# FFN pipeline: second PSUM pair for feature block 1, and the last block and closing token tiles done by halves in a new order

A Trainium2 kernel in raw Bass, reviewed for correctness before it was run.

## The reference

~~~python
import jax, jax.numpy as jnp
from jax import lax
import numpy as np
D_MODEL = 1024
BATCH = 1
SEQ = 1024
DEPTH = 1
CHUNK = 64
MIX_WIDTH = D_MODEL
CONV_WIDTH = MIX_WIDTH // 2
CONV_KERNEL = 31
HGRN_WIDTH = MIX_WIDTH - CONV_WIDTH
HGRN_HEAD_DIM = 128
HGRN_HEADS = HGRN_WIDTH // HGRN_HEAD_DIM
IN_WIDTH = 2 * CONV_WIDTH + 4 * HGRN_WIDTH
D_FF = -(-8 * D_MODEL // (3 * 256)) * 256
N_MOD = 6
EPS = 1e-6
kernel_name = "hymba_conformer_hgrn2_adaln_block"
def rms_norm(x, g):
    xf = x.astype(jnp.float32)
    y = xf * lax.rsqrt(jnp.mean(xf * xf, axis=-1, keepdims=True) + EPS)
    return (y * g.astype(jnp.float32)).astype(x.dtype)
def layer_norm(x, g, b):
    xf = x.astype(jnp.float32)
    mu = jnp.mean(xf, axis=-1, keepdims=True)
    var = jnp.mean(jnp.square(xf - mu), axis=-1, keepdims=True)
    y = (xf - mu) * lax.rsqrt(var + EPS)
    return (y * g.astype(jnp.float32) + b.astype(jnp.float32)).astype(x.dtype)
def conformer_conv(val, gate, w, b, ln_g, ln_b):
    u = val * jax.nn.sigmoid(gate)
    y = lax.conv_general_dilated(
        u, w[:, None, :].astype(u.dtype), window_strides=(1,),
        padding=[(CONV_KERNEL - 1, 0)],
        dimension_numbers=('NWC', 'WIO', 'NWC'),
        feature_group_count=u.shape[-1]) + b.astype(u.dtype)
    return jax.nn.silu(layer_norm(y, ln_g, ln_b))
def hgrn2(q_raw, f_raw, i_raw, g_raw, lb, norm_g):
    B, S, _ = q_raw.shape
    n_chunks = S // CHUNK
    f32 = jnp.float32
    q = jax.nn.silu(q_raw.astype(f32))
    z = f_raw.astype(f32)
    lb = lb.astype(f32)
    log_f = jnp.logaddexp(jnp.log(lb), jnp.log1p(-lb) + jax.nn.log_sigmoid(z))
    k = (1.0 - lb) * jax.nn.sigmoid(-z)
    v = i_raw.astype(f32)
    def to_chunks(t):
        return t.reshape(B, n_chunks, CHUNK, HGRN_HEADS, HGRN_HEAD_DIM).transpose(1, 0, 3, 2, 4)
    qc, kc, vc = to_chunks(q), to_chunks(k), to_chunks(v)
    bc = jnp.cumsum(to_chunks(log_f), axis=3)
    mask = jnp.tril(jnp.ones((CHUNK, CHUNK), dtype=bool))[:, :, None]
    def step(state, inp):
        q_, k_, v_, b_ = inp
        rel = jnp.where(mask, b_[:, :, :, None, :] - b_[:, :, None, :, :], -jnp.inf)
        scores = jnp.einsum('bhtsk,bhsk->bhts', jnp.exp(rel) * q_[:, :, :, None, :], k_)
        o = (jnp.einsum('bhts,bhsv->bhtv', scores, v_)
             + jnp.einsum('bhtk,bhkv->bhtv', q_ * jnp.exp(b_), state))
        b_end = b_[:, :, -1:, :]
        state = (jnp.exp(b_end[:, :, 0, :])[..., None] * state
                 + jnp.einsum('bhsk,bhsv->bhkv', k_ * jnp.exp(b_end - b_), v_))
        return state, o
    s0 = jnp.zeros((B, HGRN_HEADS, HGRN_HEAD_DIM, HGRN_HEAD_DIM), f32)
    _, o = lax.scan(step, s0, (qc, kc, vc, bc))
    o = o.transpose(1, 0, 3, 2, 4).reshape(B, S, HGRN_HEADS, HGRN_HEAD_DIM)
    o = rms_norm(o, norm_g).reshape(B, S, HGRN_WIDTH)
    return (o * jax.nn.silu(g_raw.astype(f32))).astype(q_raw.dtype)
def setup_inputs(seed: int = 0) -> dict:
    key = jax.random.key(seed)
    ks = jax.random.split(key, 20)
    nrm = lambda k, shape, s: jax.random.normal(k, shape, jnp.float32) * s
    gain = lambda k, shape: 1.0 + nrm(k, shape, 0.05)
    return {
        "x": nrm(ks[0], (BATCH, SEQ, D_MODEL), 1.0),
        "c": nrm(ks[1], (BATCH, D_MODEL), 1.0),
        "w_ada": nrm(ks[2], (DEPTH, D_MODEL, N_MOD * D_MODEL), D_MODEL ** -0.5),
        "b_ada": nrm(ks[3], (DEPTH, N_MOD * D_MODEL), 0.02),
        "g_pre_mix": gain(ks[4], (DEPTH, D_MODEL)),
        "g_post_mix": gain(ks[5], (DEPTH, D_MODEL)),
        "w_in": nrm(ks[6], (DEPTH, D_MODEL, IN_WIDTH), D_MODEL ** -0.5),
        "conv_w": nrm(ks[7], (DEPTH, CONV_KERNEL, CONV_WIDTH), CONV_KERNEL ** -0.5),
        "conv_b": nrm(ks[8], (DEPTH, CONV_WIDTH), 0.02),
        "conv_ln_g": gain(ks[9], (DEPTH, CONV_WIDTH)),
        "conv_ln_b": nrm(ks[10], (DEPTH, CONV_WIDTH), 0.02),
        "hgrn_lower_bounds": nrm(ks[11], (DEPTH, HGRN_WIDTH), 0.1),
        "hgrn_norm_g": gain(ks[12], (DEPTH, HGRN_HEAD_DIM)),
        "w_out": nrm(ks[13], (DEPTH, MIX_WIDTH, D_MODEL), MIX_WIDTH ** -0.5),
        "g_pre_ffn": gain(ks[14], (DEPTH, D_MODEL)),
        "g_post_ffn": gain(ks[15], (DEPTH, D_MODEL)),
        "w_ffn_in": nrm(ks[16], (DEPTH, D_MODEL, 2 * D_FF), D_MODEL ** -0.5),
        "w_ffn_out": nrm(ks[17], (DEPTH, D_FF, D_MODEL), D_FF ** -0.5),
    }
def reference(x, c, w_ada, b_ada, g_pre_mix, g_post_mix, w_in, conv_w, conv_b,
              conv_ln_g, conv_ln_b, hgrn_lower_bounds, hgrn_norm_g, w_out,
              g_pre_ffn, g_post_ffn, w_ffn_in, w_ffn_out):
    lb_all = jnp.cumsum(jax.nn.softmax(hgrn_lower_bounds.astype(jnp.float32), axis=0), axis=0)
    lb_all = lb_all - lb_all[0:1]
    cond = jax.nn.silu(c)
    splits = [CONV_WIDTH, 2 * CONV_WIDTH,
              2 * CONV_WIDTH + HGRN_WIDTH,
              2 * CONV_WIDTH + 2 * HGRN_WIDTH,
              2 * CONV_WIDTH + 3 * HGRN_WIDTH]
    for l in range(DEPTH):
        mod = cond @ w_ada[l] + b_ada[l]
        sh1, sc1, gt1, sh2, sc2, gt2 = [m[:, None, :] for m in jnp.split(mod, N_MOD, axis=-1)]
        h = rms_norm(x, g_pre_mix[l]) * (1.0 + sc1) + sh1
        zin = h @ w_in[l]
        cv_val, cv_gate, q, f, i, og = jnp.split(zin, splits, axis=-1)
        out_a = conformer_conv(cv_val, cv_gate, conv_w[l], conv_b[l], conv_ln_g[l], conv_ln_b[l])
        out_b = hgrn2(q, f, i, og, lb_all[l], hgrn_norm_g[l])
        mix = jnp.concatenate([out_a, out_b], axis=-1) @ w_out[l]
        x = x + gt1 * rms_norm(mix, g_post_mix[l])
        h2 = rms_norm(x, g_pre_ffn[l]) * (1.0 + sc2) + sh2
        gate, up = jnp.split(h2 @ w_ffn_in[l], 2, axis=-1)
        y = (jax.nn.silu(gate) * up) @ w_ffn_out[l]
        x = x + gt2 * rms_norm(y, g_post_ffn[l])
    return x
_drawn_inputs = setup_inputs
def setup_inputs(seed=0):
    import zlib
    import numpy as np
    out = dict(_drawn_inputs(seed))
    spreads = {}
    factors = {'conv_b': 6.503, 'conv_ln_g': 2.985, 'conv_ln_b': 8.0, 'hgrn_norm_g': 3.073}
    for name, (base, spread) in spreads.items():
        noise = np.random.default_rng([zlib.crc32(name.encode()), seed]).standard_normal(out[name].shape)
        drawn = base * np.exp(spread * noise) if base else spread * noise
        out[name] = __import__('jax').numpy.asarray(drawn.astype(out[name].dtype))
    for name, factor in factors.items():
        out[name] = (out[name] * factor).astype(out[name].dtype)
    return out
~~~

## The kernel before

This version passed the check below.

Parts that the change does not touch are left out, as marked.

~~~python
from contextlib import ExitStack
import concourse.bass as bass
from concourse import mybir
F32 = mybir.dt.float32
F32R = mybir.dt.float32r
BF16 = mybir.dt.bfloat16
I32 = mybir.dt.int32
ALU = mybir.AluOpType
ACT = mybir.ActivationFunctionType
AX_X = mybir.AxisListType.X
ds = bass.ds
P = 128
D = 1024
S = 1024
KT = D // P
TT = S // P
HALF = 512
CHUNK = 64
TAPS = 31
HEADS = 4
CT = 4
FFT = 22
FB = FFT // 2
D_FF = FFT * P
EPS = 1e-6
HALVES = [1, 2, 4, 8, 16, 32, 64]
RAW = 2
WS = 3
N_IN = 6 * 4
N_OUT = KT
ROW_C, ROW_BADA, ROW_GPRE1, ROWS_FIRST, ROW_GPOST1, ROW_GPRE2, ROW_GPOST2 = 0, 8, 56, 64, 64, 72, 80
ROW_CB, ROW_LNG, ROW_LNB, ROW_LB, ROW_NG, ROWS = 88, 92, 96, 100, 104, 105
CONV_KINDS = (("gate", 4), ("val", 0), ("i", 16), ("f", 12), ("q", 8))
CHUNKS = [(kind, t, base + t) for t in range(4) for kind, base in CONV_KINDS] + [("og", t, 20 + t) for t in range(4)]
SLOTS = ["VT", "VT", "DIAG", "DIAG", "S", "M"] + ["S"] * 6 + ["KDT", "KDT", "C", "C", "O", "O", "OT", "OT"]
ACT_SLOTS = ("VT", "KDT", "OT")
PLACES = [0, 1, 4, 5, 7, 9, 10, 13, 16, 19, 22, 25, 27, 28, 30, 31, 33, 34, 38, 39]
PLACES_LAST = [0, 0, 3, 4, 6, 7, 8, 9, 11, 13, 14, 16, 18, 19, 20, 21, 24, 25, 30, 31]
U_AT = 16
ADA_RING = 3
GROUPS = [(0, 0), (1, 0), (0, 1), (1, 1)] + [(kt, half) for kt in range(2, KT) for half in range(2)]
M_SLOT = 5
TAPS_FIRST = [37, 37, 37, 44]
TAPS_EARLY = 26
VEC_LOADS = 9
CREDIT = 1
F_PLAIN = 3
F0 = N_IN + N_OUT
def ffn_chunks():
    made = [("G", 0), ("U", 0)]
    for bk in range(FB):
        for f in (2 * bk + 1, 2 * bk + 2):
            if f < FFT:
                made += [("G", f), ("U", f)] if f < F_PLAIN else [("G", f), ("S", f), ("R", f), ("U", f)]
        made += [("D", 2 * bk), ("D", 2 * bk + 1)]
    return made
FFN_CHUNKS = ffn_chunks()
FFN_LOADS = [c for c in FFN_CHUNKS if c[0] not in ("S", "R")]
def chunk_at(kind, f):
    return F0 + FFN_CHUNKS.index((kind, f))
def load_at(kind, f):
# ... lines 62 to 80 left out
A_HEAD = slot_count(ACT_SLOTS, len(SLOTS))
D_HEAD = len(SLOTS) - A_HEAD
def build(nc, t_in, out):
# ... lines 84 to 91 left out
    with ctx:
        def sem(name):
            return ctx.enter_context(nc.semaphore(name))
        def group(specs):
            made = []
            with ExitStack() as place:
                for name, shape, dt in specs:
                    made.append(place.enter_context(nc.sbuf_tensor(name, shape, dt)))
            return made
        def keep(name, shape, dt=F32):
            return ctx.enter_context(nc.sbuf_tensor(name, shape, dt))
# ... lines 103 to 144 left out
        pair = [ctx.enter_context(nc.psum_tensor(f"pair{i}", [P, S], F32)) for i in range(4)]
# ... lines 146 to 203 left out
        ggb_ready = sem("ggb_ready")
        tail_ss = sem("tail_ss")
        tail_read = sem("tail_read")
        tail_done = sem("tail_done")
        last_done = sem("last_done")
        x1_ss = sem("x1_ss")
        x1_stored = sem("x1_stored")
        x1_back = [sem(f"x1_back{i}") for i in range(4)]
        sums_ready = sem("sums_ready")
        t_full = sem("t_full")
        t_high = sem("t_high")
        t_ready = sem("t_ready")
        gu_made = sem("gu_made")
        gu_copied = sem("gu_copied")
        gu_summed = sem("gu_summed")
        gate_silu = sem("gate_silu")
        ufull_ready = sem("ufull_ready")
        uhi_ready = sem("uhi_ready")
        u_ready = sem("u_ready")
# ... lines 223 to 247 left out
        OUT_K = [4, 5, 6, 0, 1, 2, 3, 7]
        def of_made(e, n):
            return gu_made, 3 * (e - F_PLAIN) + n
        def of_copied(e, n):
            return gu_copied, 3 * (e - F_PLAIN) + n
        def of_summed(e, n):
            return gu_summed, 6 * (e - F_PLAIN) + n
        def quarter(src, k, n):
            return src[k][:, :, n * HALF:(n + 1) * HALF]
        h_hi, h_lo = (ha_hi, hb_hi), (ha_lo, hb_lo)
        T_PLACE = {1: 3, 3: 0, 2: 1, 4: 2}
        def quarter_sum(n):
            return yt[:, 2 * n:2 * n + 2, :].rearrange("p t (a n) -> p (t a) n", a=2)
        def turn_group(g):
            return g % KT, g // KT
        def out_pair(i):
            return pair[i + 2 if i < 2 else i % 2]
        def modulated(call, g):
            return full_act if g % 2 else full_ready, 8 * (call - 1) + g // 2 + 1
        def group_bank(g):
            return bank(4 + g % 4)
        passed = sem("passed")
        def apart(eng, *waits):
# ... lines 271 to 275 left out
        def _(sp):
# ... lines 277 to 290 left out
            def load_ada(n):
                if n >= 32:
                    return
                if n >= 2:
                    if (n - 2) % KT == 0:
                        sp.wait_ge(ada_product, n - 1)
                    else:
                        sp.wait_ge(ada_added, added(n - 2))
                t, j = divmod(n, KT)
                sp.dma_start(ada[:, n % 2, :], w_ada_d[:, j, (t + 2) * D:(t + 3) * D]).then_inc(ada_loaded[n % 2], 16)
            columns = w_ada_d[:, :, 0:2 * D].rearrange("p j (s n) -> p j s n", s=2)
            def load_block(b):
                if b >= ADA_RING:
                    sp.wait_ge(acc_ready, b - ADA_RING + 1)
                for q in range(4):
                    rows, s_ = slice(q // 2 * 4, q // 2 * 4 + 4), q % 2
# ... lines 307 to 309 left out
            for i in range(TT):
                if i == 4:
                    for g in range(RAW):
                        load_chunk(g)
                sp.dma_start(x0[:, i, :], x_d[:, i, :]).then_inc(x_loaded[i], 16)
            for b in range(1, 4):
                load_block(b)
            for g in range(RAW, 5):
                load_chunk(g)
            sp.wait_ge(h_ready, 16)
            load_ada(0)
            load_ada(1)
# ... lines 322 to 326 left out
            for g in range(N_IN + WS, N_IN + N_OUT):
                load_chunk(g)
            sp.wait_ge(mix_lo, N_OUT)
            for i in range(4):
                sp.dma_start(x1[:, 2 * i:2 * i + 2, :], x_d[:, 2 * i:2 * i + 2, :]).then_inc(x1_loaded[i], 16)
            for n, (kind, f) in enumerate(FFN_LOADS):
                base = f * P + (D_FF if kind == "U" else 0)
                src = w_down_d[:, f:f + 1, :] if kind == "D" else w_up_d[:, :, base:base + P]
                kind, f = FFN_LOADS[n - RAW]
                if n < RAW:
                    load(F0 + n, src, F0 + n - 1)
                elif kind == "G" and f >= F_PLAIN:
                    sp.wait_ge(sums_ready, f - F_PLAIN + 1)
                    load(F0 + n, src, None)
                else:
                    load(F0 + n, src, chunk_at(kind, f) + 1)
            sp.wait_ge(x1_stored, 16 * TT)
            apart(sp, (w_used, chunk_at("U", FFT - 1) + 1))
            for i in range(4):
                sp.dma_start(x1[:, 2 * i:2 * i + 2, :], out_d[:, 2 * i:2 * i + 2, :]).then_inc(x1_back[i], 16)
            for i in range(TT):
                if i < TT - 1:
                    sp.wait_ge(tail_done, TT + i + 1)
                else:
                    sp.wait_ge(last_done, 1)
                sp.dma_start(out_d[:, i, :], x1[:, i, :]).then_inc(out_stored, 16)
            sp.wait_ge(out_stored, 16 * TT)
        @block.gpsimd
        def _(pool):
            me = Tally(pool, pool_self)
            me.done(pool.memset(ident[:, :], 0.0))
            pool.memset(ones[:, :], 1.0).then_inc(consts_ready, 1)
# ... lines 359 to 372 left out
            def split(j, loads, free, to=None, after_ring=False):
# ... lines 374 to 378 left out
                me.wait()
                pool.tensor_tensor(lo, src, hi, ALU.subtract).then_inc(w_split, 1)
            def low(g):
                pool.wait_ge(hi_done, g - WS + 1)
# ... lines 383 to 386 left out
            def add_ada(n):
                pool.wait_ge(ada_product, n + 1)
                if n % KT > 1:
                    pool.wait_ge(ada_added, added(n) - 1)
                pool.tensor_tensor(acc[:, :], acc[:, :], ada[:, n % 2, :], ALU.add).then_inc(ada_added, 1)
            def mix_head(t):
                pool.wait_ge(act_slots, A_HEAD * (t + 1))
                pool.wait_ge(*chunk_freed(20 + t))
                pool.tensor_tensor(ot[:, t, :], ot[:, t, :], og[:, :], ALU.mult).then_inc(mix_ready, 1)
            for g in range(2):
                split_at(g)
# ... lines 398 to 420 left out
            def other_sums(f):
# ... lines 422 to 424 left out
                me.wait()
                pool.tensor_tensor(s4, a[:, HALF:D], s2, ALU.subtract).then_inc(sums_ready, 1)
            def split_ffn(kind, f):
                g = chunk_at(kind, f)
# ... lines 429 to 444 left out
                if g >= F0 + WS:
                    pool.wait_ge(w_used, g - WS + 1)
                else:
                    pool.wait_ge(ring_free, 1)
# ... lines 449 to 452 left out
            def split_apart(n):
                g = N_IN + n
                split(g, 16 * (g // RAW + 1), None, (wo_hi[:, n - WS, :], wo_lo[:, n - WS, :]))
            pool.wait_ge(pe_slots, HEADS * len(SLOTS))
            pool.wait_ge(act_slots, HEADS * A_HEAD)
            for n in range(WS, N_OUT):
                split_apart(n)
            for kind, f in FFN_CHUNKS:
                split_ffn(kind, f)
            for i in range(TT - 1):
                pool.wait_ge(tail_read, TT + i + 1)
                pool.wait_ge(x1_back[i // 2], 16)
                pool.tensor_tensor(x1[:, i, :], x1[:, i, :], last_tmp[:, i % 2, :], ALU.add).then_inc(tail_done, 1)
        @block.scalar
        def _(act):
            me = Tally(act, act_self)
            def root_mean_square(src, junk, col, which, count):
                me.done(act.activation(junk, src, ACT.Square, accum_out=ss[:, which, col:col + 1]))
                me.wait()
                return act.activation(rs[:, which, col:col + 1], ss[:, which, col:col + 1], ACT.Sqrt,
                                      scale=1.0 / count, bias=EPS)
            a = lambda t, n: t.rearrange("l (r c) -> (l r) c", c=P)
# ... lines 475 to 483 left out
            act.wait_ge(c_turned, 1)
            act.activation(cond[:, :], bank(7)[:, 0:KT], ACT.Silu).then_inc(cond_ready, 1)
            def hi_parts(call, full, groups):
                for g in groups:
# ... lines 488 to 495 left out
                    dst = (ha_hi if kt < 4 else hb_hi)[:, kt % 4, half * HALF:(half + 1) * HALF]
                    act.activation(dst, full[:, g % 2, :], ACT.Copy).then_inc(hi_ready, 1)
            def squares(tiles):
                for i in tiles:
                    act.wait_ge(x_loaded[i], 16)
                    root_mean_square(x0[:, i, :], w_hi[:, 2, :], i, 0, D).then_inc(ss_ready, 1)
            def full_and_high(g):
# ... lines 503 to 509 left out
                dst = (ha_hi if kt < 4 else hb_hi)[:, kt % 4, half * HALF:(half + 1) * HALF]
                act.activation(dst, full0[:, g % 2, :], ACT.Copy).then_inc(hi_ready, 1)
            squares(range(TT))
            for g in range(16):
# ... lines 514 to 517 left out
            def high(g):
                act.wait_ge(raw_loaded[g % RAW], 16 * (g // RAW + 1))
                act.wait_ge(w_used, g - WS + 1)
                act.activation(w_hi[:, g % WS, :], raw[:, g % RAW, :], ACT.Copy).then_inc(hi_done, 1)
            def evacuate(g):
                kind, t, _ = CHUNKS[g]
                src = pair[g % 2][:, :]
                if kind == "val":
                    return
                act.wait_ge(w_used, g + 1)
                if kind == "gate":
                    if t:
                        act.wait_ge(u_evac, t)
                    act.activation(sg[:, :], src, ACT.Sigmoid).then_inc(chunk_evac, 1)
                elif kind == "i":
                    if t:
                        act.wait_ge(*slot_done(t - 1, 1))
                    act.activation(vt[:, :], src, ACT.Copy).then_inc(chunk_evac, 1)
                elif kind == "f":
                    if t:
# ... lines 538 to 547 left out
                elif kind == "q":
                    if t:
                        act.wait_ge(*slot_done(t - 1, 17))
                    act.activation(qk[:, 0, :], src, ACT.Silu).then_inc(chunk_evac, 1)
                else:
                    if t:
                        act.wait_ge(mix_ready, t)
                    act.activation(og[:, :], src, ACT.Silu).then_inc(chunk_evac, 1)
            def product(n):
                t, j = divmod(n, KT)
# ... lines 558 to 632 left out
            def mix_high(n, src):
                kt = OUT_K[n]
                act.activation((ha_hi if kt < 4 else hb_hi)[:, kt % 4, :], src, ACT.Copy).then_inc(mix_hi, 1)
            evacuate(N_IN - 1)
            swish(0)
# ... lines 638 to 644 left out
            def tail_norm(src, junk, i):
                root_mean_square(src, junk, i, 1, D).then_inc(tail_ss, 1)
            def x1_norm(i):
                act.wait_ge(tail_done, i + 1)
                root_mean_square(x1[:, i, :], tail_tmp[:, 1, :], i, 3, D).then_inc(x1_ss, 1)
            for i in range(TT):
                act.wait_ge(w_used, N_IN + i + 1)
                tail_norm(out_pair(i)[:, :], tail_tmp[:, 1, :], i)
                x1_norm(i)
                act.dma_start(out_d[:, i, :], x1[:, i, :]).then_inc(x1_stored, 16)
                if i in (4, 5):
                    hi_parts(1, full1, range(4 * (i - 4), 4 * (i - 3)))
            hi_parts(1, full1, range(8, 14))
            act.preload_act_table_set("silu_and_others")
            hi_parts(1, full1, range(14, 16))
            def silu_gate(e):
                act.wait_ge(w_used, chunk_at("G", e) + 1)
                if e:
                    act.wait_ge(ufull_ready, e)
                act.activation(gate[:, :], pair[0][:, :], ACT.Silu).then_inc(gate_silu, 1)
            def seven_parts(e):
                first, second = slice(0, HALF), slice(HALF, S)
                act.wait_ge(w_used, chunk_at("G", e) + 1)
                act.activation(part[:, 0, :], bank(1), ACT.Copy).then_inc(gu_copied, 1)
                act.wait_ge(*of_summed(e, 1))
                act.activation(gate[:, first], gate[:, first], ACT.Silu).then_inc(gu_copied, 1)
                act.wait_ge(*of_summed(e, 6))
                act.activation(gate[:, second], gate[:, second], ACT.Silu).then_inc(gu_copied, 1)
            def gate_parts(e):
                if e < F_PLAIN:
                    silu_gate(e)
                else:
                    seven_parts(e)
            def u_hi_part(e):
                act.wait_ge(ufull_ready, e + 1)
                if e >= 2:
                    act.wait_ge(w_used, chunk_at("D", e // 2 * 2 - 1) + 1)
                act.activation(u_hi[:, e % 2, :], ufull[:, :], ACT.Copy).then_inc(uhi_ready, 1)
            act.wait_ge(h_ready, 32)
            gate_parts(0)
            u_hi_part(0)
            act.wait_ge(x1_stored, 16 * TT)
            def token_high(n, dst):
                act.activation(dst, quarter_sum(T_PLACE[n]), ACT.Copy).then_inc(t_high, 1)
            act.wait_ge(t_full, 1)
            token_high(3, t_hi[:, 1, :, :])
            for e in range(1, FFT):
                if e == 2:
                    act.wait_ge(t_full, 2)
                    token_high(2, t_hi[:, 0, :, :])
                    act.wait_ge(t_full, 3)
                    token_high(4, t_hi[:, 2, :, :])
                gate_parts(e)
                if e == 2:
                    act.wait_ge(w_used, chunk_at("U", 2) + 1)
                    token_high(1, quarter(h_hi, 0, 1))
                u_hi_part(e)
            for i in range(TT):
                act.wait_ge(y_added, (FB - 1) * TT + i + 1 + CREDIT)
                tail_norm(yt[:, i, :], pair[1][:, :], i)
        @block.vector
        def _(dve):
            me = Tally(dve, dve_self)
            dve.sem_inc(y_added, CREDIT)
            dve.wait_ge(vec_turned, 1)
            dve.tensor_copy(vec[:, 0:ROWS_FIRST], bank(7)[:, 0:ROWS_FIRST]).then_inc(vec_ready, 1)
            dve.wait_ge(vec_ready, 1)
            me.done(dve.tensor_scalar(scale_bias[:, :], vec[:, ROW_BADA + KT:ROW_BADA + 2 * KT], 1.0, None, ALU.add))
            def other_vectors():
# ... lines 714 to 717 left out
                lbv = vec[:, ROW_LB:ROW_LB + HEADS]
                dve.tensor_tensor(lb_tmp[:, 0, :], lbv, lbv, ALU.subtract).then_inc(vec_ready, 1)
            def lower_bounds():
                dve.wait_ge(cond_ready, 2)
# ... lines 722 to 726 left out
                me.wait()
                dve.tensor_scalar(one_less_lb[:, :], lb_tmp[:, 2, :], -1.0, 1.0, ALU.mult, ALU.add).then_inc(vec_ready, 1)
            def normalise(dst, src, col, which):
                me.done(dve.reciprocal(rs[:, which, col:col + 1], rs[:, which, col:col + 1]))
# ... lines 731 to 938 left out
            def centre(t):
                dve.scalar_tensor_tensor(out=y4[:, t, :], in0=pair[2][:, :], scalar=-1.0 / (CT * P), in1=y4[:, t, :],
                                         op0=ALU.mult, op1=ALU.add).then_inc(ln_dve, 1)
            def add_square(t):
                dve.wait_ge(ln_act, t + 1)
# ... lines 944 to 958 left out
            def split_head(n):
# ... lines 960 to 963 left out
                me.wait()
                dve.tensor_tensor(hb_lo[:, kt % 4, :], ot[:, n, :], hb_hi[:, kt % 4, :], ALU.subtract).then_inc(mix_lo, 1)
            for period in range(5):
                for piece in range(0 if period else 16, 40 if period < 4 else 32):
# ... lines 968 to 985 left out
            def mix_low(n, src):
                kt = OUT_K[n]
                hi, lo = (ha_hi, ha_lo) if kt < 4 else (hb_hi, hb_lo)
                dve.wait_ge(mix_hi, n - 2)
                dve.tensor_tensor(lo[:, kt % 4, :], src, hi[:, kt % 4, :], ALU.subtract).then_inc(mix_lo, 1)
            dve.wait_ge(ln_act, CT + 2)
            for t in range(CT):
                dve.tensor_tensor(y4[:, t, :], y4[:, t, :], pair[2][:, :], ALU.mult).then_inc(ln_dve, 1)
            dve.wait_ge(act_slots, HEADS * A_HEAD)
            dve.wait_ge(*chunk_freed(N_IN - 1))
            dve.wait_ge(mix_ready, 3)
            dve.tensor_tensor(ot[:, 3, :], ot[:, 3, :], og[:, :], ALU.mult).then_inc(mix_ready, 1)
            dve.wait_ge(ggb_pe, 1)
            dve.tensor_copy(ggb[:, :], pair[3][:, :]).then_inc(ggb_ready, 1)
            for t in range(CT):
                mix_low(3 + t, y4[:, t, :])
            mix_low(7, ot[:, 3, :])
            def scaled_product(i, src, dst, count, gain=ggb):
                dve.wait_ge(tail_ss, count)
                me.done(dve.reciprocal(rs[:, 1, i:i + 1], rs[:, 1, i:i + 1]))
                me.wait()
                dve.scalar_tensor_tensor(out=dst, in0=src, scalar=rs[:, 1, i:i + 1], in1=gain[:, :],
                                         op0=ALU.mult, op1=ALU.mult).then_inc(tail_read, 1)
            def residual(i):
                scaled_product(i, out_pair(i)[:, :], tail_tmp[:, 1, :], i + 1)
                dve.wait_ge(tail_read, i + 1)
                dve.wait_ge(x1_loaded[i // 2], 16)
                dve.tensor_tensor(x1[:, i, :], x1[:, i, :], tail_tmp[:, 1, :], ALU.add).then_inc(tail_done, 1)
            def next_norm(i):
                dve.wait_ge(x1_ss, i + 1)
                if i >= 4:
                    dve.wait_ge(turned, 16 + 8)
                normalise(xs[:, i % 4, :], x1[:, i, :], i, 3).then_inc(xs_ready, 1)
            for i in range(TT):
                residual(i)
                if i in (4, 5):
                    modulate(1, full1, range(4 * (i - 4), 4 * (i - 3)))
                if i != 4:
                    for n in (4, 5) if i == 5 else (i,):
                        next_norm(n)
            modulate(1, full1, range(8, 16))
            def u_full(e):
                dve.wait_ge(gate_silu, e + 1)
                dve.wait_ge(w_used, chunk_at("U", e) + 1)
                if e:
                    dve.wait_ge(u_ready, e)
                dve.tensor_tensor(ufull[:, :], gate[:, :], pair[1][:, :], ALU.mult).then_inc(ufull_ready, 1)
            def seven_sums(e):
                g1, g2, u1, u2 = gate[:, 0:HALF], gate[:, HALF:S], ufull[:, 0:HALF], ufull[:, HALF:S]
                p1, p16 = part[:, 0, :], part[:, 1, :]
                dve.wait_ge(*of_copied(e, 1))
                dve.wait_ge(*of_made(e, 1))
                dve.tensor_tensor(g1, p1, bank(0), ALU.add).then_inc(gu_summed, 1)
                dve.wait_ge(*of_made(e, 2))
                dve.tensor_tensor(p16, p1, bank(2), ALU.add).then_inc(gu_summed, 1)
                dve.wait_ge(w_used, chunk_at("S", e) + 1)
                dve.wait_ge(*of_summed(e, 2))
                dve.tensor_tensor(g2, p16, bank(3), ALU.add).then_inc(gu_summed, 1)
                dve.wait_ge(*of_made(e, 3))
                dve.tensor_tensor(u1, p16, bank(0), ALU.add).then_inc(gu_summed, 1)
                dve.wait_ge(*of_summed(e, 3))
                dve.tensor_tensor(u2, g2, bank(0), ALU.add).then_inc(gu_summed, 1)
                dve.wait_ge(w_used, chunk_at("R", e) + 1)
                dve.tensor_tensor(g2, g2, bank(1), ALU.add).then_inc(gu_summed, 1)
                dve.wait_ge(*of_copied(e, 3))
                dve.wait_ge(*of_summed(e, 5))
                me.done(dve.tensor_tensor(u2, u2, g2, ALU.mult))
                dve.wait_ge(w_used, chunk_at("U", e) + 1)
                me.done(dve.tensor_tensor(u1, u1, bank(2), ALU.add))
                me.wait()
                dve.tensor_tensor(u1, u1, g1, ALU.mult).then_inc(ufull_ready, 1)
            def u_parts(e):
                if e < F_PLAIN:
                    u_full(e)
                else:
                    seven_sums(e)
            def quarter_full(n, k, half):
                me.done(dve.tensor_tensor(quarter_sum(n), quarter(h_hi, k, half), quarter(h_lo, k, half), ALU.add))
            def difference(dst, a, b):
                return dve.tensor_tensor(quarter_sum(dst), quarter_sum(a), quarter_sum(b), ALU.subtract)
            def token_low(n, lo, hi):
                dve.tensor_tensor(lo, quarter_sum(T_PLACE[n]), hi, ALU.subtract).then_inc(t_ready, 1)
            def token_sums():
                quarter_full(0, 0, 1)
# ... lines 1070 to 1085 left out
                dve.wait_ge(t_high, 3)
                token_low(4, t_lo[:, 2, :, :], t_hi[:, 2, :, :])
            def last_token_low(n):
                dve.wait_ge(t_high, 4)
                dve.tensor_tensor(quarter(h_lo, 0, 1)[:, n, :], quarter_sum(T_PLACE[1])[:, n, :],
                                  quarter(h_hi, 0, 1)[:, n, :], ALU.subtract).then_inc(t_ready, 1)
            def u_low(e):
                dve.wait_ge(uhi_ready, e + 1)
                dve.tensor_tensor(u_lo[:, e % 2, :], ufull[:, :], u_hi[:, e % 2, :], ALU.subtract).then_inc(u_ready, 1)
            def add_tile(bk, i):
                if i < TT - 1:
                    dve.wait_ge(down_ready, bk * (TT - 1) + (i + 1))
                else:
                    dve.wait_ge(w_used, chunk_at("D", 2 * bk + 1) + 1)
                if bk == 0:
                    dve.tensor_copy(yt[:, i, :], pair[2 + i % 2][:, :]).then_inc(y_added, 1)
                    return
                dve.tensor_tensor(yt[:, i, :], yt[:, i, :], pair[2 + i % 2][:, :], ALU.add).then_inc(y_added, 1)
            u_parts(0)
            u_low(0)
            token_sums()
            for e in range(1, FFT):
                u_parts(e)
                if e % 2 == 0:
                    for i in range(TT):
                        add_tile(e // 2 - 1, i)
                        if e == 2 and i in (1, 2):
                            last_token_low(2 * i - 2)
                            last_token_low(2 * i - 1)
                u_low(e)
                if e == 1:
                    more_token_sums()
            dve.wait_ge(ggb_pe, 2)
            for i in range(TT):
                add_tile(FB - 1, i)
                if i:
                    if i >= 3:
                        dve.wait_ge(tail_done, TT + i - 2)
                    scaled_product(i - 1, yt[:, i - 1, :], last_tmp[:, (i - 1) % 2, :], TT + i, pair[0])
            i = TT - 1
            dve.wait_ge(y_added, FB * TT + CREDIT)
            me.done(dve.tensor_tensor(pair[2][:, :], yt[:, i, :], pair[0][:, :], ALU.mult))
            dve.wait_ge(tail_ss, TT + i + 1)
            me.done(dve.reciprocal(rs[:, 1, i:i + 1], rs[:, 1, i:i + 1]))
            me.wait()
            dve.wait_ge(x1_back[3], 16)
            dve.scalar_tensor_tensor(out=x1[:, i, :], in0=pair[2][:, :], scalar=rs[:, 1, i:i + 1],
                                     in1=x1[:, i, :], op0=ALU.mult, op1=ALU.add).then_inc(last_done, 1)
        @block.tensor
        def _(pe):
            pe.wait_ge(consts_ready, 2)
            pe.wait_ge(c_loaded, 16)
            pe.transpose(bank(7)[:, 0:KT], rows_a[0:KT, :], ident[0:KT, 0:KT]).then_inc(c_turned, 1)
            pe.wait_ge(first_loaded, 32)
            pe.wait_ge(cond_ready, 1)
# ... lines 1141 to 1177 left out
            def project_group(g):
# ... lines 1179 to 1183 left out
                for n in range(2):
# ... lines 1185 to 1189 left out
                    if g == 2 * KT - 1:
                        i_.then_inc(w_used, 1)
            mod_sums(0)
            mod_sums(1)
# ... lines 1194 to 1290 left out
            for period in range(5):
                for piece in range(0 if period else 16, 40 if period < 4 else 32):
# ... lines 1293 to 1304 left out
                    if n == KT - 1:
                        i_.then_inc(w_used, 1)
                    elif g == N_IN - 1 and n == 3:
                        i_.then_inc(hb_free, 1)
# ... lines 1309 to 1312 left out
            def gg_rows(call, dst):
# ... lines 1314 to 1316 left out
                i_.then_inc(ggb_pe, 1)
            def token_product(dst, x_hi, x_lo, wh, wl, first, last):
                for s_, (x, w) in enumerate([(x_hi, wh), (x_hi, wl), (x_lo, wh)]):
                    for half in range(2):
# ... lines 1321 to 1351 left out
            for i in range(TT - 2):
                if i >= 4:
                    pe.wait_ge(tail_read, i - 1)
                out_tile(i, range(WS + 1 if i < 4 else 0, N_OUT)).then_inc(w_used, 1)
                if i in (4, 5):
                    turn_tiles(1, xs, range(4 * (i - 4), 4 * (i - 3)))
            for i in (TT - 2, TT - 1):
                pe.wait_ge(tail_read, i - 1)
                i_ = out_tile(i, range(WS))
            i_.then_inc(ring_free, 1)
            for i in (TT - 2, TT - 1):
                out_tile(i, range(WS, N_OUT)).then_inc(w_used, 1)
            pe.wait_ge(h_ready, 16 + 8)
            def project_part(dst, slot, kt, half):
                cols = slice(half * HALF, (half + 1) * HALF)
                hi, lo = (ha_hi, ha_lo) if kt < 4 else (hb_hi, hb_lo)
                w = slice(kt * P, (kt + 1) * P)
                wh, wl = w_hi[:, slot, w], w_lo[:, slot, w]
                for s_, (a, x) in enumerate([(wh, hi), (wh, lo), (wl, hi)]):
                    i_ = pe.matmul(dst[:, cols], a, x[:, kt % 4, cols], start=kt == 0 and s_ == 0,
                                   stop=kt == KT - 1 and s_ == 2)
                return i_
            def gate_up(e):
                g = chunk_at("G", e)
                pe.wait_ge(w_split, g + 1)
                pe.wait_ge(gate_silu, e)
                project(pair[0], g % WS).then_inc(w_used, 1)
                pe.wait_ge(w_split, g + 2)
                pe.wait_ge(ufull_ready, e)
                project(pair[1], (g + 1) % WS).then_inc(w_used, 1)
            def product(dst, slot, col, x_hi, x_lo):
                for n in range(4):
                    w = slice((col + n) * P, (col + n + 1) * P)
                    wh, wl = w_hi[:, slot, w], w_lo[:, slot, w]
                    for s_, (a, x) in enumerate([(wh, x_hi), (wh, x_lo), (wl, x_hi)]):
                        i_ = pe.matmul(dst, a, x[:, n, :], start=n == 0 and s_ == 0, stop=n == 3 and s_ == 2)
                return i_
            def of_quarter(dst, slot, col, k, half):
                return product(dst, slot, col, quarter(h_hi, k, half), quarter(h_lo, k, half))
            def of_sum(dst, slot, col, n):
                return product(dst, slot, col, t_hi[:, n, :, :], t_lo[:, n, :, :])
            def seven_products(e):
                g, s, r, u_ = (chunk_at(kind, e) for kind in "GSRU")
                pe.wait_ge(w_split, g + 1)
                pe.wait_ge(*(of_summed(e - 1, 5) if e > F_PLAIN else (gate_silu, e)))
                of_quarter(bank(0), g % WS, 4, 1, 0).then_inc(gu_made, 1)
                if e > F_PLAIN:
                    pe.wait_ge(*of_summed(e - 1, 6))
                of_quarter(bank(1), g % WS, 0, 0, 0).then_inc(w_used, 1)
                pe.wait_ge(w_split, s + 1)
                pe.wait_ge(t_ready, 7)
                pe.wait_ge(ufull_ready, e)
                of_sum(bank(2), s % WS, 4, 0).then_inc(gu_made, 1)
                of_quarter(bank(3), s % WS, 0, 0, 1).then_inc(w_used, 1)
                pe.wait_ge(w_split, r + 1)
                pe.wait_ge(*of_summed(e, 1))
                of_sum(bank(0), r % WS, 0, 1).then_inc(gu_made, 1)
                pe.wait_ge(*of_copied(e, 1))
                of_quarter(bank(1), r % WS, 4, 1, 1).then_inc(w_used, 1)
                pe.wait_ge(w_split, u_ + 1)
                pe.wait_ge(*of_summed(e, 2))
                of_sum(bank(2), u_ % WS, 4, 2).then_inc(w_used, 1)
            def down(bk):
                for i in range(TT):
                    pe.wait_ge(y_added, bk * TT + max(0, i - 1) + CREDIT)
                    tokens = slice(i * P, (i + 1) * P)
                    for n in range(2):
                        g = chunk_at("D", 2 * bk + n)
                        if i == 0:
                            pe.wait_ge(w_split, g + 1)
                            pe.wait_ge(u_ready, bk * 2 + n + 1)
                        i_ = token_product(pair[2 + i % 2], u_hi[:, n, tokens], u_lo[:, n, tokens],
                                           w_hi[:, g % WS, :], w_lo[:, g % WS, :], n == 0, n == 1)
                    if i < TT - 1:
                        i_.then_inc(down_ready, 1)
                    else:
                        i_.then_inc(w_used, 2)
            pe.wait_ge(w_split, F0 + 1)
            pe.wait_ge(tail_read, TT - 1)
            for kt in range(KT):
                project_part(pair[0], F0 % WS, kt, 0)
            turn_tiles(1, xs, range(8, 11))
            pe.wait_ge(w_split, F0 + 2)
            pe.wait_ge(tail_read, TT)
            for kt in range(KT):
                project_part(pair[1], (F0 + 1) % WS, kt, 0)
                if kt % 4 == 3:
                    turn_tiles(1, xs, [11 + kt // 4])
            for kt in range(KT):
                pe.wait_ge(h_ready, 16 + 8 + kt + 1)
                for n in range(2):
                    i_ = project_part(pair[n], (F0 + n) % WS, kt, 1)
                    if kt == KT - 1:
                        i_.then_inc(w_used, 1)
                if 13 + kt < 16:
                    turn_tiles(1, xs, [13 + kt])
            for e in range(1, FFT):
                if e < F_PLAIN:
                    gate_up(e)
                else:
                    seven_products(e)
                if e % 2 == 0:
                    down(e // 2 - 1)
            pe.wait_ge(ufull_ready, FFT)
            gg_rows(1, pair[0])
            down(FB - 1)
_SHAPES = [("x", (1, S, D)), ("c", (1, D)), ("w_ada", (1, D, 6 * D)), ("b_ada", (1, 6 * D)), ("g_pre_mix", (1, D)),
           ("g_post_mix", (1, D)), ("w_in", (1, D, 3 * D)), ("conv_w", (1, TAPS, CT * P)), ("conv_b", (1, CT * P)),
           ("conv_ln_g", (1, CT * P)), ("conv_ln_b", (1, CT * P)), ("hgrn_lower_bounds", (1, HEADS * P)),
           ("hgrn_norm_g", (1, P)), ("w_out", (1, D, D)), ("g_pre_ffn", (1, D)), ("g_post_ffn", (1, D)),
           ("w_ffn_in", (1, D, 2 * D_FF)), ("w_ffn_out", (1, D_FF, D))]
def kernel(**inputs):
    import numpy as np
# ... lines 1465 to 1468 left out
    for name, shape in _SHAPES:
# ... lines 1470 to 1472 left out
        t_in[name] = nc.dram_tensor(f"in_{name}", a.shape, mybir.dt.from_np(a.dtype), kind="ExternalInput").ap()
    out = nc.dram_tensor("out", (1, S, D), F32, kind="ExternalOutput").ap()
# ... lines 1475 to 1478 left out
~~~

## The change

The change lets the tensor engine start FFN block 1 without waiting for block 0's gate and product, by placing block 1's gate and up projections in `pair[2]` and `pair[3]`, which are idle then. At the far end, block 21's activations are finished and split in two token halves. The last `down` pass walks the token tiles in the order `LAST`, upper half first, so that it starts before the lower half is ready. The residual adds, norms, reloads and stores of the tail follow the same order.

~~~diff
--- before.py
+++ after.py
@@ -44,8 +44,9 @@
 TAPS_EARLY = 26
 VEC_LOADS = 9
 CREDIT = 1
 F_PLAIN = 3
+LAST = [4, 5, 6, 7, 0, 1, 2, 3]
 F0 = N_IN + N_OUT
 def ffn_chunks():
     made = [("G", 0), ("U", 0)]
     for bk in range(FB):
@@ -209,8 +210,11 @@
         x1_ss = sem("x1_ss")
         x1_stored = sem("x1_stored")
         x1_back = [sem(f"x1_back{i}") for i in range(4)]
         sums_ready = sem("sums_ready")
+        last_full = sem("last_full")
+        last_high = sem("last_high")
+        last_u = sem("last_u")
         t_full = sem("t_full")
         t_high = sem("t_high")
         t_ready = sem("t_ready")
         gu_made = sem("gu_made")
@@ -257,8 +261,10 @@
         h_hi, h_lo = (ha_hi, hb_hi), (ha_lo, hb_lo)
         T_PLACE = {1: 3, 3: 0, 2: 1, 4: 2}
         def quarter_sum(n):
             return yt[:, 2 * n:2 * n + 2, :].rearrange("p t (a n) -> p (t a) n", a=2)
+        def gu_pair(e, n):
+            return pair[n + (2 if e == 1 else 0)]
         def turn_group(g):
             return g % KT, g // KT
         def out_pair(i):
             return pair[i + 2 if i < 2 else i % 2]
@@ -341,13 +347,13 @@
                 else:
                     load(F0 + n, src, chunk_at(kind, f) + 1)
             sp.wait_ge(x1_stored, 16 * TT)
             apart(sp, (w_used, chunk_at("U", FFT - 1) + 1))
-            for i in range(4):
+            for i in (2, 3, 0, 1):
                 sp.dma_start(x1[:, 2 * i:2 * i + 2, :], out_d[:, 2 * i:2 * i + 2, :]).then_inc(x1_back[i], 16)
-            for i in range(TT):
-                if i < TT - 1:
-                    sp.wait_ge(tail_done, TT + i + 1)
+            for n, i in enumerate(LAST):
+                if n < TT - 1:
+                    sp.wait_ge(tail_done, TT + n + 1)
                 else:
                     sp.wait_ge(last_done, 1)
                 sp.dma_start(out_d[:, i, :], x1[:, i, :]).then_inc(out_stored, 16)
             sp.wait_ge(out_stored, 16 * TT)
@@ -458,12 +464,12 @@
             for n in range(WS, N_OUT):
                 split_apart(n)
             for kind, f in FFN_CHUNKS:
                 split_ffn(kind, f)
-            for i in range(TT - 1):
-                pool.wait_ge(tail_read, TT + i + 1)
+            for n, i in enumerate(LAST[:-1]):
+                pool.wait_ge(tail_read, TT + n + 1)
                 pool.wait_ge(x1_back[i // 2], 16)
-                pool.tensor_tensor(x1[:, i, :], x1[:, i, :], last_tmp[:, i % 2, :], ALU.add).then_inc(tail_done, 1)
+                pool.tensor_tensor(x1[:, i, :], x1[:, i, :], last_tmp[:, n % 2, :], ALU.add).then_inc(tail_done, 1)
         @block.scalar
         def _(act):
             me = Tally(act, act_self)
             def root_mean_square(src, junk, col, which, count):
@@ -660,9 +666,9 @@
             def silu_gate(e):
                 act.wait_ge(w_used, chunk_at("G", e) + 1)
                 if e:
                     act.wait_ge(ufull_ready, e)
-                act.activation(gate[:, :], pair[0][:, :], ACT.Silu).then_inc(gate_silu, 1)
+                act.activation(gate[:, :], gu_pair(e, 0)[:, :], ACT.Silu).then_inc(gate_silu, 1)
             def seven_parts(e):
                 first, second = slice(0, HALF), slice(HALF, S)
                 act.wait_ge(w_used, chunk_at("G", e) + 1)
                 act.activation(part[:, 0, :], bank(1), ACT.Copy).then_inc(gu_copied, 1)
@@ -679,8 +685,14 @@
                 act.wait_ge(ufull_ready, e + 1)
                 if e >= 2:
                     act.wait_ge(w_used, chunk_at("D", e // 2 * 2 - 1) + 1)
                 act.activation(u_hi[:, e % 2, :], ufull[:, :], ACT.Copy).then_inc(uhi_ready, 1)
+            def last_u_hi():
+                for n, cols in enumerate((slice(HALF, S), slice(0, HALF))):
+                    act.wait_ge(last_full, n + 1)
+                    if n == 0:
+                        act.wait_ge(w_used, chunk_at("D", FFT - 3) + 1)
+                    act.activation(u_hi[:, 1, cols], ufull[:, cols], ACT.Copy).then_inc(last_high, 1)
             act.wait_ge(h_ready, 32)
             gate_parts(0)
             u_hi_part(0)
             act.wait_ge(x1_stored, 16 * TT)
@@ -697,11 +709,14 @@
                 gate_parts(e)
                 if e == 2:
                     act.wait_ge(w_used, chunk_at("U", 2) + 1)
                     token_high(1, quarter(h_hi, 0, 1))
-                u_hi_part(e)
-            for i in range(TT):
-                act.wait_ge(y_added, (FB - 1) * TT + i + 1 + CREDIT)
+                if e < FFT - 1:
+                    u_hi_part(e)
+                else:
+                    last_u_hi()
+            for n, i in enumerate(LAST):
+                act.wait_ge(y_added, (FB - 1) * TT + n + 1 + CREDIT)
                 tail_norm(yt[:, i, :], pair[1][:, :], i)
         @block.vector
         def _(dve):
             me = Tally(dve, dve_self)
@@ -1028,9 +1043,12 @@
                 dve.wait_ge(gate_silu, e + 1)
                 dve.wait_ge(w_used, chunk_at("U", e) + 1)
                 if e:
                     dve.wait_ge(u_ready, e)
-                dve.tensor_tensor(ufull[:, :], gate[:, :], pair[1][:, :], ALU.mult).then_inc(ufull_ready, 1)
+                dve.tensor_tensor(ufull[:, :], gate[:, :], gu_pair(e, 1)[:, :], ALU.mult).then_inc(ufull_ready, 1)
+            def last_low(n, cols):
+                dve.wait_ge(last_high, n + 1)
+                dve.tensor_tensor(u_lo[:, 1, cols], ufull[:, cols], u_hi[:, 1, cols], ALU.subtract).then_inc(last_u, 1)
             def seven_sums(e):
                 g1, g2, u1, u2 = gate[:, 0:HALF], gate[:, HALF:S], ufull[:, 0:HALF], ufull[:, HALF:S]
                 p1, p16 = part[:, 0, :], part[:, 1, :]
                 dve.wait_ge(*of_copied(e, 1))
@@ -1048,13 +1066,21 @@
                 dve.wait_ge(w_used, chunk_at("R", e) + 1)
                 dve.tensor_tensor(g2, g2, bank(1), ALU.add).then_inc(gu_summed, 1)
                 dve.wait_ge(*of_copied(e, 3))
                 dve.wait_ge(*of_summed(e, 5))
-                me.done(dve.tensor_tensor(u2, u2, g2, ALU.mult))
+                if e == FFT - 1:
+                    dve.tensor_tensor(u2, u2, g2, ALU.mult).then_inc(last_full, 1)
+                    last_low(0, slice(HALF, S))
+                else:
+                    me.done(dve.tensor_tensor(u2, u2, g2, ALU.mult))
                 dve.wait_ge(w_used, chunk_at("U", e) + 1)
                 me.done(dve.tensor_tensor(u1, u1, bank(2), ALU.add))
                 me.wait()
-                dve.tensor_tensor(u1, u1, g1, ALU.mult).then_inc(ufull_ready, 1)
+                if e == FFT - 1:
+                    dve.tensor_tensor(u1, u1, g1, ALU.mult).then_inc(last_full, 1)
+                    last_low(1, slice(0, HALF))
+                else:
+                    dve.tensor_tensor(u1, u1, g1, ALU.mult).then_inc(ufull_ready, 1)
             def u_parts(e):
                 if e < F_PLAIN:
                     u_full(e)
                 else:
@@ -1091,17 +1117,18 @@
                                   quarter(h_hi, 0, 1)[:, n, :], ALU.subtract).then_inc(t_ready, 1)
             def u_low(e):
                 dve.wait_ge(uhi_ready, e + 1)
                 dve.tensor_tensor(u_lo[:, e % 2, :], ufull[:, :], u_hi[:, e % 2, :], ALU.subtract).then_inc(u_ready, 1)
-            def add_tile(bk, i):
-                if i < TT - 1:
-                    dve.wait_ge(down_ready, bk * (TT - 1) + (i + 1))
+            def add_tile(bk, n):
+                i = LAST[n] if bk == FB - 1 else n
+                if n < TT - 1:
+                    dve.wait_ge(down_ready, bk * (TT - 1) + (n + 1))
                 else:
                     dve.wait_ge(w_used, chunk_at("D", 2 * bk + 1) + 1)
                 if bk == 0:
-                    dve.tensor_copy(yt[:, i, :], pair[2 + i % 2][:, :]).then_inc(y_added, 1)
+                    dve.tensor_copy(yt[:, i, :], pair[2 + n % 2][:, :]).then_inc(y_added, 1)
                     return
-                dve.tensor_tensor(yt[:, i, :], yt[:, i, :], pair[2 + i % 2][:, :], ALU.add).then_inc(y_added, 1)
+                dve.tensor_tensor(yt[:, i, :], yt[:, i, :], pair[2 + n % 2][:, :], ALU.add).then_inc(y_added, 1)
             u_parts(0)
             u_low(0)
             token_sums()
             for e in range(1, FFT):
@@ -1111,25 +1138,26 @@
                         add_tile(e // 2 - 1, i)
                         if e == 2 and i in (1, 2):
                             last_token_low(2 * i - 2)
                             last_token_low(2 * i - 1)
-                u_low(e)
+                if e < FFT - 1:
+                    u_low(e)
                 if e == 1:
                     more_token_sums()
             dve.wait_ge(ggb_pe, 2)
-            for i in range(TT):
-                add_tile(FB - 1, i)
-                if i:
-                    if i >= 3:
-                        dve.wait_ge(tail_done, TT + i - 2)
-                    scaled_product(i - 1, yt[:, i - 1, :], last_tmp[:, (i - 1) % 2, :], TT + i, pair[0])
-            i = TT - 1
+            for n in range(TT):
+                add_tile(FB - 1, n)
+                if n:
+                    if n >= 3:
+                        dve.wait_ge(tail_done, TT + n - 2)
+                    scaled_product(LAST[n - 1], yt[:, LAST[n - 1], :], last_tmp[:, (n - 1) % 2, :], TT + n, pair[0])
+            i = LAST[-1]
             dve.wait_ge(y_added, FB * TT + CREDIT)
             me.done(dve.tensor_tensor(pair[2][:, :], yt[:, i, :], pair[0][:, :], ALU.mult))
-            dve.wait_ge(tail_ss, TT + i + 1)
+            dve.wait_ge(tail_ss, 2 * TT)
             me.done(dve.reciprocal(rs[:, 1, i:i + 1], rs[:, 1, i:i + 1]))
             me.wait()
-            dve.wait_ge(x1_back[3], 16)
+            dve.wait_ge(x1_back[i // 2], 16)
             dve.scalar_tensor_tensor(out=x1[:, i, :], in0=pair[2][:, :], scalar=rs[:, 1, i:i + 1],
                                      in1=x1[:, i, :], op0=ALU.mult, op1=ALU.add).then_inc(last_done, 1)
         @block.tensor
         def _(pe):
@@ -1373,13 +1401,15 @@
                 return i_
             def gate_up(e):
                 g = chunk_at("G", e)
                 pe.wait_ge(w_split, g + 1)
-                pe.wait_ge(gate_silu, e)
-                project(pair[0], g % WS).then_inc(w_used, 1)
+                if e > 1:
+                    pe.wait_ge(gate_silu, e - 1)
+                project(gu_pair(e, 0), g % WS).then_inc(w_used, 1)
                 pe.wait_ge(w_split, g + 2)
-                pe.wait_ge(ufull_ready, e)
-                project(pair[1], (g + 1) % WS).then_inc(w_used, 1)
+                if e > 1:
+                    pe.wait_ge(ufull_ready, e - 1)
+                project(gu_pair(e, 1), (g + 1) % WS).then_inc(w_used, 1)
             def product(dst, slot, col, x_hi, x_lo):
                 for n in range(4):
                     w = slice((col + n) * P, (col + n + 1) * P)
                     wh, wl = w_hi[:, slot, w], w_lo[:, slot, w]
@@ -1411,19 +1441,23 @@
                 pe.wait_ge(w_split, u_ + 1)
                 pe.wait_ge(*of_summed(e, 2))
                 of_sum(bank(2), u_ % WS, 4, 2).then_inc(w_used, 1)
             def down(bk):
-                for i in range(TT):
-                    pe.wait_ge(y_added, bk * TT + max(0, i - 1) + CREDIT)
+                for m, i in enumerate(LAST if bk == FB - 1 else range(TT)):
+                    pe.wait_ge(y_added, bk * TT + max(0, m - 1) + CREDIT)
                     tokens = slice(i * P, (i + 1) * P)
                     for n in range(2):
                         g = chunk_at("D", 2 * bk + n)
-                        if i == 0:
+                        if m == 0:
                             pe.wait_ge(w_split, g + 1)
+                        if bk == FB - 1 and n == 1:
+                            if m in (0, 4):
+                                pe.wait_ge(last_u, m // 4 + 1)
+                        elif m == 0:
                             pe.wait_ge(u_ready, bk * 2 + n + 1)
-                        i_ = token_product(pair[2 + i % 2], u_hi[:, n, tokens], u_lo[:, n, tokens],
+                        i_ = token_product(pair[2 + m % 2], u_hi[:, n, tokens], u_lo[:, n, tokens],
                                            w_hi[:, g % WS, :], w_lo[:, g % WS, :], n == 0, n == 1)
-                    if i < TT - 1:
+                    if m < TT - 1:
                         i_.then_inc(down_ready, 1)
                     else:
                         i_.then_inc(w_used, 2)
             pe.wait_ge(w_split, F0 + 1)
@@ -1451,9 +1485,9 @@
                 else:
                     seven_products(e)
                 if e % 2 == 0:
                     down(e // 2 - 1)
-            pe.wait_ge(ufull_ready, FFT)
+            pe.wait_ge(*of_summed(FFT - 1, 6))
             gg_rows(1, pair[0])
             down(FB - 1)
 _SHAPES = [("x", (1, S, D)), ("c", (1, D)), ("w_ada", (1, D, 6 * D)), ("b_ada", (1, 6 * D)), ("g_pre_mix", (1, D)),
            ("g_post_mix", (1, D)), ("w_in", (1, D, 3 * D)), ("conv_w", (1, TAPS, CT * P)), ("conv_b", (1, CT * P)),
~~~

## The check

The check is the build for the chip, then a run in the instruction-level simulator with its race detector on. The run must end, and the outputs must be finite and agree with the reference within bounds. The ways it can end:

A. it passes
B. a data race: two accesses to the same memory (SBUF, PSUM or DRAM) that nothing orders, a PSUM bank conflict among them
C. a semaphore race: a wait that different increments can meet, or an increment or clear that is not ordered with a wait and can change what the wait sees
D. deadlock or hang: instructions wait on each other for ever, whether the build finds the cycle, the simulator stops, or the run times out
E. NaN or inf turns up in an output or on the way
F. wrong values: finite, but they differ from the reference by more than the check allows
G. a read of memory that was never written or still holds another tile's data, or an access out of bounds
H. the build refuses the kernel: no space, an operand or instruction that the hardware rules do not allow, or a check of the builder such as low-precision accumulation
I. the chip stops the program with an error

## The review, before the run

**Block 1 in `pair[2]`/`pair[3]`, entry.** The previous users are the `turn_tiles` transposes (banks 4 to 7). The tensor engine waits `h_ready, 16 + 8 + kt + 1`, up to 32, before `gate_up(1)`. All sixteen groups have been read by then, so entry is safe.

**Block 2 in `pair[0]`/`pair[1]`.** It needs block 0's readers done. `gate_silu >= 1` and `ufull_ready >= 1` say exactly that. `seven_products(3)` then waits `gate_silu >= 3` and `ufull_ready >= 3`. Safe.

**Block 1 in `pair[2]`/`pair[3]`, exit.** This place deserves the least trust. ScalarE reads `pair[2]` in `silu_gate(1)` and signals `gate_silu = 2`. VectorE reads `pair[3]` in `u_full(1)` and signals `ufull_ready = 2`. The next writer is `down(0)`, after `gate_up(2)`. Its first `token_product` (m = 0, n = 0) writes `pair[2]` with start set. The tensor engine's waits up to that point are:
- `gate_silu >= 1` and `ufull_ready >= 1` in `gate_up(2)`, which cover block 0 only. The old code waited for 2 here.
- `y_added >= 0 + 0 + CREDIT = 1`, met by the initial `sem_inc`.
- `w_split` for D0. The visible Pool wait behind it is `w_used, g - WS + 1`, which the tensor engine itself raises after U1.
- `u_ready >= bk * 2 + n + 1 = 1`, raised by `u_low(0)`, which VectorE issues before `u_parts(1)`.

None of these follows the ScalarE read of `pair[2]`. The wait `u_ready >= 2` would order it through `u_full(1)`, but it stands at n = 1, after the n = 0 matmuls have already overwritten the pair. `pair[3]` is first written at m = 1, after that wait, so only `pair[2]` is exposed.

In practice about 20 µs of block 2 matmuls separate the two accesses, so values would probably be right. The order is still only timing. The Trainium skill's PSUM page says the hardware does not arbitrate a matmul write against a ScalarE read of the same bank and quadrant.

**Last block by halves.** `last_full` 1 and 2 follow the upper and lower products. ScalarE answers with `last_high`, VectorE with `last_u`. `down(10)` waits `last_u >= 1` at m = 0 and `>= 2` at m = 4, which matches tiles 4–7 then 0–3. For n = 0 it waits `u_ready >= 21`, and `u_low(0..20)` gives 21. `last_u_hi` keeps the D19 wait that frees slot 1. VectorE's later read of the upper half passes through `last_full` and `last_high`. No cycle was found.

**`ufull_ready`.** It now ends at 21, and no remaining wait asks for 22.

**`gg_rows(1, pair[0])`.** `of_summed(21, 6)` follows every VectorE read of banks 0 and 1. The ScalarE copy of bank 1 precedes sum 1. The remaining read is bank 2. Safe.

**Last `down` pass.** m = 0 needs `y_added` 81, which is 1 + 80. The two pairs alternate by m and by n alike in `down` and `add_tile`. `down_ready` counts by position, not by tile.

**Tail.** `tail_ss` at `TT + n` matches ScalarE's `LAST` order, and the final 16 is right. `last_tmp` uses `(n - 1) % 2` on the writer and `n % 2` on Pool; `tail_done >= TT + n - 2` frees the slot.

**Reload and store.** Each add waits `x1_back[i // 2]`, the last tile (3) waits `x1_back[1]`, and each store follows its add. No `out_d` write overtakes its read.

**`pair[1]` as ScalarE scratch and `pair[2]` as VectorE scratch.** Both follow their last readers through `y_added`.

**Numerics, shapes and dtypes.** The arithmetic is unchanged; the slices of 512 columns agree on both sides.

Chances: A 9%, B 82%, C 2%, D 2%, E 1%, F 2%, G 1%, H 1%, I 0%.

Forecast: B.

## The result

The version failed with a data race.

~~~text
PsumBankConflict: PSUM bank conflict (core 0): PE WRITE(pair2) and the earlier Activation READ(pair2) both use PSUM bank 4, partitions 0-31, and nothing orders them: the earlier instruction is Activation instruction #298 and engine PE is only synchronized with Activation instructions through #296. Two engines may not access one 2048-byte PSUM bank within the same 32-partition quadrant at the same time, reads included and whether or not their bytes overlap (here partitions 0-127 on Activation and 0-127 on PE): the bank is one single-ported RAM per partition and the hardware does not arbitrate. On trn2 the NEFF runs to completion and NRT reports TRAINIUM_NC_ERROR_TYPE_PSUM_COLLISION (NRT_EXEC_COMPLETED_WITH_ERR, code 1004), a colliding read can return corrupted data and a colliding Activation or DVE write is mostly dropped; measured for every pairing of a PE write, an Activation read or write and a DVE read or write in one block, clean across quadrants and across banks. Order the two with a semaphore wait, or put them on different banks. (neuron-cc's scheduler fences such pairs, in a pass concourse does not run; Tile serializes the accesses to each PSUM bank.)
Prior Instruction I-2077 : ACT Activation wait:S[ufull_ready]>=1 out=[dt.float32@gate_set:[[1024, 128], [1, 1024]]] in=[dt.float32@pair2_set:[[1024, 128], [1, 1024]], 0, 1, 0] func=ActivationFunctionType.Silu  update:S[gate_silu]++1
Current Instruction I-7157 :  PE Matmult wait:S[u_ready]>=1 out=[dt.float32@pair2_set:[[1024, 128], [1, 512]]] in=[dt.float32r@w_hi_set+2048:[[3072, 128], [1, 512]], dt.float32r@u_hi_set:[[2048, 128], [1, 128]]] start_tensor_calc=True stop_tensor_calc=False tile_size=(128, 128) tile_position=(0, 0) 
~~~

## The repair

A later version passed the same check. Against the failing version:

~~~diff
--- before.py
+++ after.py
@@ -1443,18 +1443,20 @@
                 of_sum(bank(2), u_ % WS, 4, 2).then_inc(w_used, 1)
             def down(bk):
                 for m, i in enumerate(LAST if bk == FB - 1 else range(TT)):
                     pe.wait_ge(y_added, bk * TT + max(0, m - 1) + CREDIT)
                     tokens = slice(i * P, (i + 1) * P)
                     for n in range(2):
                         g = chunk_at("D", 2 * bk + n)
                         if m == 0:
                             pe.wait_ge(w_split, g + 1)
+                        if bk == 0 and m == 0 and n == 0:
+                            pe.wait_ge(ufull_ready, 2)
                         if bk == FB - 1 and n == 1:
                             if m in (0, 4):
                                 pe.wait_ge(last_u, m // 4 + 1)
                         elif m == 0:
                             pe.wait_ge(u_ready, bk * 2 + n + 1)
                         i_ = token_product(pair[2 + m % 2], u_hi[:, n, tokens], u_lo[:, n, tokens],
                                            w_hi[:, g % WS, :], w_lo[:, g % WS, :], n == 0, n == 1)
                     if m < TT - 1:
                         i_.then_inc(down_ready, 1)
~~~

## Why

**The two instructions.** The tool names a ScalarE `Silu` that reads `pair2`, waits `ufull_ready` at 1 and increments `gate_silu`. That is `silu_gate(1)`: its wait is `act.wait_ge(ufull_ready, e)` with e = 1, and `gu_pair(1, 0)` is `pair[2]`. The other is a matmul into `pair2` with a wait on `u_ready` at 1. Its weights are `w_hi_set+2048`. `chunk_at("D", 0)` is 32 + 6 = 38, and 38 % 3 is slot 2. Slot 2 starts at element 2048 of a row of 3072. So the matmul is the first one of `down(0)`, at m = 0 and n = 0, and it starts the accumulation group.

**How the order was lost.** Before the change, block 1 used `pair[0]` and `pair[1]`. The FFN blocks' gate and up projections never touched `pair[2]` before `down(0)`. The change adds `return pair[n + (2 if e == 1 else 0)]`, so block 1 now shares `pair[2]` and `pair[3]` with the down pass.

In the same change, `gate_up(2)` went from waiting `gate_silu` and `ufull_ready` at 2 to `pe.wait_ge(gate_silu, e - 1)` and `pe.wait_ge(ufull_ready, e - 1)`, both 1. For the buffers that block 2 writes this is right: `pair[0]` and `pair[1]` were last read for block 0. But the old value 2 would also have put PE after block 1's `Silu`. The weaker waits leave nothing that does so before that matmul.

**What PE has waited for at that matmul.** In program order:
- `gate_up(1)` waits on neither semaphore, because of `if e > 1`.
- `gate_up(2)` waits both at 1, which is block 0.
- `down(0)` waits `y_added` at 1, which `dve.sem_inc(y_added, CREDIT)` meets.
- The wait on `w_split` goes through Pool. Pool's shown wait there is `w_used` at 38 - 3 + 1 = 36, which PE raises itself after block 1's up projection.
- `u_ready` at 1 comes from `u_low(0)`, which follows block 0's `u_hi_part`.

None follows `silu_gate(1)`. The tool agrees: PE is synchronized with Activation only through #296, and the read is #298. The wait `u_ready` at 2 would close the gap, but it stands at n = 1, after the n = 0 matmuls have been issued to the same pair. `pair[3]` is first written at m = 1, after that wait, so it is covered.

**The repair.** The only added lines are `if bk == 0 and m == 0 and n == 0:` and `pe.wait_ge(ufull_ready, 2)`. The second increment of `ufull_ready` comes from `u_full(1)` on VectorE, which first runs `dve.wait_ge(gate_silu, e + 1)`, that is 2. The ScalarE read of `pair[2]` raises that count on completion. The chain is ScalarE read, `gate_silu` 2, VectorE product, `ufull_ready` 2, PE write.

This is a cure, since a real dependency now stands before the write. It adds no cycle: `u_full(1)` needs `gate_silu` 2, `w_used` after the block 1 up projection, and `u_ready` 1, and all of these come without `down(0)`. Later down passes need no such line, because the only readers of `pair[2]` and `pair[3]` in between are the `add_tile` calls, which `y_added` covers. The repair changes nothing in the split last block or the `LAST` order, and the repaired version passed, so those parts did not cause this failure.

Waiting `gate_silu` at 2 in the same place would by the code also order `pair[2]` (not run).

**Not settled.** The report shows that nothing orders the two accesses, not that they met in time. It names bank 4 only; the second half of the same pair was exposed alike by the code.

## On a chip

Yes, if the timing lets the accesses meet: the Trainium skill's PSUM page says a matmul write and a ScalarE read of one bank and quadrant are not arbitrated, raise `PSUM_COLLISION`, and can return wrong data to the reader. If ScalarE ran later still, it would by the code read down-projection sums as the gate. No run shown measures how far apart the two accesses fall, and block 2's projections lie between them on PE, so the harm may be rare.

## The review in hindsight

The review named both instructions and the right letter. The deciding step was listing every wait PE passes before the first write of `pair[2]`, instead of stopping at the waits the change had edited. It then placed the useful one correctly: "it stands at n = 1, after the n = 0 matmuls have already overwritten the pair". The tool's matmul, with its wait on `u_ready` at 1, is exactly that case. Separating `pair[3]`, covered by the later wait, from `pair[2]` was also right.

One flaw: "In practice about 20 µs of block 2 matmuls separate the two accesses, so values would probably be right." Nothing shown measures that gap. The figure fits 96 matmuls at the roughly 216 ns of the bf16 case, but the tool message shows the weights `w_hi` as float32r, whose rate is not given. It also counts only PE's work and not how late ScalarE may be. The forecast does not rest on it.

## What to carry to other kernels

When a buffer is moved to other PSUM banks so that an earlier wait can be relaxed, check both ends. The wait that is relaxed may be the one that would have put the moved buffer's readers before the next writer of the new banks. List every wait the next writer passes before its first instruction on those banks, and check, for each reader of them, that one of these waits can be met only after its last read. A wait one inner iteration too late does not protect the first write.
